# A change to a kernel

A Trainium2 kernel in Tile. Each change is traced through the code before it is run; then its result is given, and at the end why.

## The reference

~~~python
import math
import jax, jax.numpy as jnp
from jax import lax
import numpy as np
D_MODEL = 1024
BATCH = 1
SEQ = 1024
DEPTH = 1
CHUNK = 64
LEFT_CHUNKS = 8
BAND = (LEFT_CHUNKS + 1) * CHUNK
Q_BLOCK = 128
EPS = 1e-6
NEG = -1e30
A_HEADS = 8
A_HEAD_DIM = 64
A_WIDTH = A_HEADS * A_HEAD_DIM
REL_CLIP = 128
B_HEADS = 4
B_HEAD_DIM = 64
B_V_DIM = 2 * B_HEAD_DIM
B_QK_WIDTH = B_HEADS * 2 * B_HEAD_DIM
B_WIDTH = B_HEADS * B_V_DIM
T5_BUCKETS = 32
T5_MAX_DIST = 128
N_BRANCH = 2
D_FF = 2816
MIX_IN = 3 * A_WIDTH + 2 * B_QK_WIDTH + B_WIDTH + N_BRANCH * D_MODEL
SPLITS = list(np.cumsum([A_WIDTH, A_WIDTH, A_WIDTH, B_QK_WIDTH, B_QK_WIDTH, B_WIDTH]).tolist())
kernel_name = "hybrid_chunk_band_diff_attn_gated_macaron"
def rms_norm(x, g):
    xf = x.astype(jnp.float32)
    y = xf * lax.rsqrt(jnp.mean(xf * xf, axis=-1, keepdims=True) + EPS)
    return (y * g.astype(jnp.float32)).astype(x.dtype)
def swiglu_ffn(x, w_in, w_out):
    gate, up = jnp.split(x @ w_in, 2, axis=-1)
    return (jax.nn.silu(gate) * up) @ w_out
def t5_bucket(rel):
    nb = T5_BUCKETS // 2
    ret = jnp.where(rel > 0, nb, 0)
    n = jnp.abs(rel)
    max_exact = nb // 2
    nf = jnp.maximum(n, 1).astype(jnp.float32)
    large = max_exact + (jnp.log(nf / max_exact) / math.log(T5_MAX_DIST / max_exact)
                         * (nb - max_exact)).astype(jnp.int32)
    large = jnp.minimum(large, nb - 1)
    return ret + jnp.where(n < max_exact, n, large)
def chunked_band_attention(q, k, v, rel_table):
    b, s, h, d = q.shape
    nc = s // CHUNK
    qc = q.reshape(b, nc, CHUNK, h, d)
    pad = ((0, 0), (LEFT_CHUNKS * CHUNK, 0), (0, 0), (0, 0))
    kp = jnp.pad(k, pad).reshape(b, nc + LEFT_CHUNKS, CHUNK, h, d)
    vp = jnp.pad(v, pad).reshape(b, nc + LEFT_CHUNKS, CHUNK, h, d)
    kb = jnp.concatenate([kp[:, i:i + nc] for i in range(LEFT_CHUNKS + 1)], axis=2)
    vb = jnp.concatenate([vp[:, i:i + nc] for i in range(LEFT_CHUNKS + 1)], axis=2)
    sc = jnp.einsum('bcqhd,bckhd->bhcqk', qc, kb).astype(jnp.float32) * (d ** -0.5)
    qi = jnp.arange(CHUNK)[:, None]
    kj = jnp.arange(BAND)[None, :]
    rel = kj - LEFT_CHUNKS * CHUNK - qi
    bias = rel_table[:, jnp.clip(rel, -REL_CLIP, REL_CLIP) + REL_CLIP]
    sc = sc + bias[:, None].astype(jnp.float32)
    key_pos = (jnp.arange(nc)[:, None] - LEFT_CHUNKS) * CHUNK + jnp.arange(BAND)[None, :]
    sc = jnp.where((key_pos >= 0)[None, None, :, None, :], sc, NEG)
    p = jax.nn.softmax(sc, axis=-1).astype(v.dtype)
    o = jnp.einsum('bhcqk,bckhd->bcqhd', p, vb)
    return o.reshape(b, s, h * d)
def diff_attention(q, k, v, t5_table, lam, lambda_init, subln_g):
    b, s, h, _, d = q.shape
    nqb = s // Q_BLOCK
    qblocks = q.reshape(b, nqb, Q_BLOCK, h, 2, d).transpose(1, 0, 2, 3, 4, 5)
    key_pos = jnp.arange(s)
    key_chunk = key_pos // CHUNK
    scale = d ** -0.5
    def block(args):
        qblk, bi = args
        q_pos = bi * Q_BLOCK + jnp.arange(Q_BLOCK)
        sc = jnp.einsum('bqhrd,bkhrd->bhrqk', qblk, k).astype(jnp.float32) * scale
        bias = t5_table[:, t5_bucket(key_pos[None, :] - q_pos[:, None])]
        sc = sc + bias[None, :, None].astype(jnp.float32)
        allowed = key_chunk[None, :] <= (q_pos // CHUNK)[:, None]
        sc = jnp.where(allowed, sc, NEG)
        p = jax.nn.softmax(sc, axis=-1)
        attn = p[:, :, 0] - lam * p[:, :, 1]
        return jnp.einsum('bhqk,bkhe->bqhe', attn.astype(v.dtype), v)
    o = lax.map(block, (qblocks, jnp.arange(nqb)))
    o = o.transpose(1, 0, 2, 3, 4).reshape(b, s, h, 2 * d)
    o = rms_norm(o, subln_g) * (1.0 - lambda_init)
    return o.reshape(b, s, h * 2 * d)
def setup_inputs(seed: int = 0) -> dict:
    key = jax.random.key(seed)
    ks = jax.random.split(key, 24)
    def dense(k, shape, fan_in):
        return jax.random.normal(k, shape, jnp.float32) * (fan_in ** -0.5)
    def gain(k, shape):
        return 1.0 + 0.05 * jax.random.normal(k, shape, jnp.float32)
    L = DEPTH
    return {
        "x": jax.random.normal(ks[0], (BATCH, SEQ, D_MODEL), jnp.float32),
        "ffn1_norm": gain(ks[1], (L, D_MODEL)),
        "ffn1_w_in": dense(ks[2], (L, D_MODEL, 2 * D_FF), D_MODEL),
        "ffn1_w_out": dense(ks[3], (L, D_FF, D_MODEL), D_FF),
        "mix_norm": gain(ks[4], (L, D_MODEL)),
        "w_mix_in": dense(ks[5], (L, D_MODEL, MIX_IN), D_MODEL),
        "b_gate": 0.02 * jax.random.normal(ks[6], (L, N_BRANCH * D_MODEL), jnp.float32),
        "rel_bias_a": 0.1 * jax.random.normal(ks[7], (L, A_HEADS, 2 * REL_CLIP + 1), jnp.float32),
        "lambda_q1": 0.1 * jax.random.normal(ks[8], (L, B_HEAD_DIM), jnp.float32),
        "lambda_k1": 0.1 * jax.random.normal(ks[9], (L, B_HEAD_DIM), jnp.float32),
        "lambda_q2": 0.1 * jax.random.normal(ks[10], (L, B_HEAD_DIM), jnp.float32),
        "lambda_k2": 0.1 * jax.random.normal(ks[11], (L, B_HEAD_DIM), jnp.float32),
        "subln_g": gain(ks[12], (L, B_V_DIM)),
        "t5_bias": 0.1 * jax.random.normal(ks[13], (B_HEADS, T5_BUCKETS), jnp.float32),
        "w_branch_a": dense(ks[14], (L, A_WIDTH, D_MODEL), A_WIDTH),
        "w_branch_b": dense(ks[15], (L, B_WIDTH, D_MODEL), B_WIDTH),
        "w_o": dense(ks[16], (L, D_MODEL, D_MODEL), D_MODEL),
        "ffn2_norm": gain(ks[17], (L, D_MODEL)),
        "ffn2_w_in": dense(ks[18], (L, D_MODEL, 2 * D_FF), D_MODEL),
        "ffn2_w_out": dense(ks[19], (L, D_FF, D_MODEL), D_FF),
        "final_norm": gain(ks[20], (D_MODEL,)),
    }
def reference(x, ffn1_norm, ffn1_w_in, ffn1_w_out, mix_norm, w_mix_in, b_gate, rel_bias_a,
              lambda_q1, lambda_k1, lambda_q2, lambda_k2, subln_g, t5_bias,
              w_branch_a, w_branch_b, w_o, ffn2_norm, ffn2_w_in, ffn2_w_out, final_norm):
    b, s, _ = x.shape
    for li in range(DEPTH):
        x = x + 0.5 * swiglu_ffn(rms_norm(x, ffn1_norm[li]), ffn1_w_in[li], ffn1_w_out[li])
        u = rms_norm(x, mix_norm[li])
        proj = u @ w_mix_in[li]
        q_a, k_a, v_a, q_b, k_b, v_b, gate_logits = jnp.split(proj, SPLITS, axis=-1)
        y_a = chunked_band_attention(q_a.reshape(b, s, A_HEADS, A_HEAD_DIM),
                                     k_a.reshape(b, s, A_HEADS, A_HEAD_DIM),
                                     v_a.reshape(b, s, A_HEADS, A_HEAD_DIM),
                                     rel_bias_a[li])
        lambda_init = 0.8 - 0.6 * math.exp(-0.3 * li)
        lam = (jnp.exp(jnp.sum(lambda_q1[li].astype(jnp.float32) * lambda_k1[li].astype(jnp.float32)))
               - jnp.exp(jnp.sum(lambda_q2[li].astype(jnp.float32) * lambda_k2[li].astype(jnp.float32)))
               + lambda_init)
        y_b = diff_attention(q_b.reshape(b, s, B_HEADS, 2, B_HEAD_DIM),
                             k_b.reshape(b, s, B_HEADS, 2, B_HEAD_DIM),
                             v_b.reshape(b, s, B_HEADS, B_V_DIM),
                             t5_bias, lam, lambda_init, subln_g[li])
        g_a, g_b = jnp.split(jax.nn.sigmoid(gate_logits + b_gate[li]), 2, axis=-1)
        merged = g_a * (y_a @ w_branch_a[li]) + g_b * (y_b @ w_branch_b[li])
        x = x + merged @ w_o[li]
        x = x + 0.5 * swiglu_ffn(rms_norm(x, ffn2_norm[li]), ffn2_w_in[li], ffn2_w_out[li])
    return rms_norm(x, final_norm)
_drawn_inputs = setup_inputs
def setup_inputs(seed=0):
    import zlib
    import numpy as np
    out = dict(_drawn_inputs(seed))
    spreads = {}
    factors = {'b_gate': 8.0,
     'rel_bias_a': 8.0,
     'lambda_k1': 8.0,
     'lambda_q2': 8.0,
     'subln_g': 3.158,
     't5_bias': 2.675,
     'ffn2_norm': 3.146}
    for name, (base, spread) in spreads.items():
        noise = np.random.default_rng([zlib.crc32(name.encode()), seed]).standard_normal(out[name].shape)
        drawn = base * np.exp(spread * noise) if base else spread * noise
        out[name] = __import__('jax').numpy.asarray(drawn.astype(out[name].dtype))
    for name, factor in factors.items():
        out[name] = (out[name] * factor).astype(out[name].dtype)
    return out
~~~

## The kernel

This version passes the check below. Parts that the changes do not touch are left out, as marked.

~~~python
import math
from contextlib import ExitStack
import concourse.bass as bass
import concourse.tile as tile
from concourse import mybir
from concourse.masks import make_identity
from concourse._compat import with_exitstack
F32 = mybir.dt.float32
F32R = mybir.dt.float32r
AF = mybir.ActivationFunctionType
ALU = mybir.AluOpType
PSUM = bass.MemoryType.PSUM
DRAM = bass.MemoryType.DRAM
P = 128
S = 1024
D = 1024
NT = S // P
KT = D // P
HALF = 512
FF = 2816
NF = FF // P
NK = NF // 2
A_HEADS, A_DIM = 8, 64
B_HEADS, B_DIM = 4, 64
REL_CLIP = 128
EPS = 1e-6
BIG = 1e30
LAMBDA_INIT = 0.8 - 0.6 * math.exp(0.0)
QA, KA, VA, QB, KB, VB, GATE = 0, 512, 1024, 1536, 2048, 2560, 3072
# ... lines 30 to 32 left out
    (-7, -7, 7), (-6, -6, 6), (-5, -5, 5), (-4, -4, 4), (-3, -3, 3),
    (-2, -2, 2), (-1, -1, 1), (0, 0, 0), (1, 1, 17), (2, 2, 18), (3, 3, 19),
    (4, 4, 20), (5, 5, 21), (6, 6, 22), (7, 7, 23), (8, 11, 24),
    (12, 15, 25), (16, 22, 26), (23, 31, 27), (32, 45, 28), (46, 128, 29),
]
RAW, WU, TF, TT = 10, 10, 10, 3
WA = 640
EA = 768
WB = 1024
HEADS = 5
SKEW = 32
EB = 1152
@with_exitstack
def hybrid_layer_kernel(ctx, tc, x, ffn1_norm, ffn1_w_in, ffn1_w_out, mix_norm, w_mix_in,
                        b_gate, rel_bias_a, lambda_q1, lambda_k1, lambda_q2, lambda_k2,
                        subln_g, t5_bias, w_branch_a, w_branch_b, w_o, ffn2_norm,
                        ffn2_w_in, ffn2_w_out, final_norm, out):
    nc = tc.nc
    x, out = x[0], out[0]
    w_mix = w_mix_in[0]
    const = ctx.enter_context(tc.tile_pool(name="const", bufs=1))
    small = ctx.enter_context(tc.tile_pool(name="small", bufs=4))
    sb = ctx.enter_context(tc.tile_pool(name="sb", bufs=1))
    dram = ctx.enter_context(tc.tile_pool(name="dram", bufs=1, space=DRAM))
    def big(shape, name, dtype=F32R):
        return sb.tile(shape, dtype, tag="big", bufs=14, name=name)
    def raw_tile(shape, name="raw", dtype=F32):
        return sb.tile(shape, dtype, tag="raw", bufs=RAW, name=name)
    def unit(shape, name="unit"):
        return sb.tile(shape, F32R, tag="w", bufs=WU, name=name)
    def temp(shape, name="temp"):
        return sb.tile(shape, F32, tag="f", bufs=TF, name=name)
    def wtemp(shape, name, dtype=F32):
        return sb.tile(shape, dtype, tag="t", bufs=TT, name=name)
    def branch_unit(shape, name):
        return wtemp(shape, name, F32R)
    ident = const.tile([P, P], F32, name="ident")
    make_identity(nc, ident)
    junk = const.tile([P, D], mybir.dt.bfloat16, name="junk")
    neg_half = const.tile([P, 1], F32, name="neg_half")
    nc.vector.memset(neg_half, -0.5)
    def split(src, hi, lo, scale=None, on_pool=False):
        if scale is None:
            nc.scalar.copy(out=hi, in_=src)
        else:
            nc.scalar.activation(out=hi, in_=src, func=AF.Copy, scale=scale)
        h = hi.bitcast(F32)
        if scale is None:
            (nc.gpsimd if on_pool else nc.vector).tensor_tensor(out=lo, in0=src, in1=h, op=ALU.subtract)
        else:
            nc.vector.scalar_tensor_tensor(out=lo, in0=src, scalar=scale, in1=h,
                                           op0=ALU.mult, op1=ALU.subtract)
    def split_units(src, make=unit, on_pool=False):
        hi, lo = (make(list(src.shape), n) for n in ("whi", "wlo"))
        split(src, hi, lo, on_pool=on_pool)
        return hi, lo
    def add(out_, a, b, op=ALU.add):
        nc.vector.tensor_tensor(out=out_, in0=a, in1=b, op=op)
    def w_cols(w, c0, n, k0=0, nk=KT):
        return w.rearrange("(k p) f -> p k f", p=P)[:, k0:k0 + nk, c0:c0 + n]
    def load(src, tile_):
        nc.sync.dma_start(out=tile_, in_=src)
        return tile_
    def move(eng, dst, src):
        eng.dma_start(out=dst.bitcast(F32), in_=src.bitcast(F32))
    def mm3(ps, a, b, first, last, shared=False):
        nc.tensor.matmul(ps, a[0], b[0], start=first, stop=False, skip_group_check=shared)
        nc.tensor.matmul(ps, a[0], b[1], start=False, stop=False, skip_group_check=shared)
        nc.tensor.matmul(ps, a[1], b[0], start=False, stop=last, skip_group_check=shared)
    def load_gain(g, eng=nc.gpsimd):
        t = sb.tile([P, D], F32, tag="gain", bufs=1, name="gain")
        eng.dma_start(out=t, in_=g.partition_broadcast(P))
        return t
    def rsqrt(v, tag="r", bufs=4):
        r = small.tile([P, 1], F32, tag=tag, bufs=bufs, name="r")
        nc.gpsimd.tensor_tensor(out=r, in0=v, in1=neg_half, op=ALU.pow)
        return r
    def halves(xt):
        return [xt[:, :HALF], xt[:, HALF:]]
    def store_rows(dst, xt):
        for d in range(2):
            nc.sync.dma_start(out=dst[:, d * HALF:(d + 1) * HALF], in_=xt[d])
    PRODUCTS = (("A11", "B11", "q"), ("S1", "T1", "r"), ("A12", "B21", "s"), ("S2", "T2", "q"),
                ("S4", "B22", "r"), ("S3", "T3", "q"), ("A22", "N4", "q"))
    U_OPS = ("A11", "A12", "S1", "S2", "S3", "S4", "A22")
    def new_u(names):
        return {n: tuple(big([P, 4, HALF], f"{n}{c}") for c in "hl") for n in names}
    class Row:
        def __init__(self, x):
            self.x, self.ssq = x, small.tile([P, 2], F32, tag="rsq", bufs=10, name="rsq")
        def take(self, d=None):
            c = slice(0, D) if d is None else slice(d * HALF, (d + 1) * HALF)
            nc.scalar.activation(out=junk[:, :c.stop - c.start], in_=self.x[:, c], func=AF.Square, scale=D ** -0.5,
                                 accum_out=self.ssq[:, d or 0:(d or 0) + 1])
        def scale(self, gain):
            v = small.tile([P, 1], F32, tag="v", name="v")
            nc.vector.tensor_scalar(out=v, in0=self.ssq[:, 0:1], scalar1=EPS, scalar2=None, op0=ALU.add)
            nc.vector.scalar_tensor_tensor(out=self.x, in0=self.x, scalar=rsqrt(v), in1=gain,
                                           op0=ALU.mult, op1=ALU.mult)
        def take_right(self, gain):
            self.take(1)
            r = self.x[:, HALF:]
            add(r, r, gain[:, HALF:], ALU.mult)
        def scale_halves(self, gain):
            v = small.tile([P, 1], F32, tag="v", name="v")
            nc.vector.scalar_tensor_tensor(out=v, in0=self.ssq[:, 0:1], scalar=EPS, in1=self.ssq[:, 1:2],
                                           op0=ALU.add, op1=ALU.add)
            r = rsqrt(v)
            left, right = halves(self.x)
            nc.scalar.activation(out=right, in_=right, func=AF.Copy, scale=r)
            nc.vector.scalar_tensor_tensor(out=left, in0=left, scalar=r, in1=gain[:, :HALF],
                                           op0=ALU.mult, op1=ALU.mult)
    def put(u, name, t, rows, ps):
        tr = ps.tile([P, 4, P], F32, tag="tr", bufs=2, name="tr")
        for k in range(4):
            nc.tensor.transpose(tr[:, k, :], rows[:, k * P:(k + 1) * P], ident)
        split(tr, *(v[:, :, t * P:(t + 1) * P] for v in u[name]))
    def norm0(t, row0, u, ps):
        for d, name in enumerate(("A11", "A12")):
            put(u, name, t, halves(row0.x)[d], ps)
    def norm1a(t, row0, row1, u, ps):
        (a11, a12), (a21, a22) = halves(row0.x), halves(row1.x)
        s1 = temp([P, HALF], "s1")
        add(s1, a21, a22)
        add(a21, a11, a21, ALU.subtract)
        put(u, "S1", t, s1, ps)
        add(a11, s1, a11, ALU.subtract)
        add(a12, a12, a11, ALU.subtract)
        put(u, "S2", t, a11, ps)
        put(u, "S4", t, a12, ps)
    def norm1b(t, row1, u, ps):
        put(u, "S3", t, halves(row1.x)[0], ps)
        put(u, "A22", t, halves(row1.x)[1], ps)
    def weight_ops(blocks, shape):
        t = {}
        def diff(name, a, b):
            t[name] = wtemp(shape, name)
            add(t[name], a, b, ALU.subtract)
            return t[name]
        def get(name):
            if name == "T1":
                diff("T1", blocks["B12"], blocks["B11"])
            elif name == "T2":
                diff("T2", blocks["B22"], t["T1"])
            elif name == "T3":
                diff("T3", blocks["B22"], blocks["B12"])
            elif name == "N4":
                diff("N4", blocks["B21"], t["T2"])
            return split_units(t[name] if name in t else blocks[name])
        return get
    class Combine:
        def __init__(self, ps, shape, sink):
            self.ps, self.shape, self.sink, self.held, self.chains = ps, shape, sink, {}, {}
            self.spill = False
        def acc(self, m):
            name = "p" if self.spill and m == 0 else PRODUCTS[m][2]
            first = name not in self.chains
            if first:
                n = math.prod(self.shape[1:])
                full = self.ps.tile([P, HALF], F32, tag="mm", bufs=6, name="prod")[:, :n]
                self.chains[name] = (full if len(self.shape) == 2 else
                                     full.rearrange("p (a b) -> p a b", a=self.shape[1]))
            return self.chains[name], first
        def after(self, m, p):
            def hold(name):
                self.held[name] = temp(self.shape, name)
                nc.scalar.copy(out=self.held[name], in_=p)
            def give(name, th, blk):
                h = self.held[name]
                add(h, p, h)
                self.sink(th, blk, h)
# ... lines 204 to 222 left out
    def flush():
        while later:
            later.pop()()
    class Pair:
        def __init__(self, w, c1, c2, u, ps, sink, spill=False):
            self.w, self.c, self.u = w, (c1, c2), u
            self.sums = Combine(ps, [P, HALF], sink)
            self.todo = list(range(len(PRODUCTS)))
            self.spill = spill
            self.sums.spill = spill
        def product(self, m, get):
            an, bn, _ = PRODUCTS[m]
            w = get(bn)
            acc, first = self.sums.acc(m)
            for k in range(4):
                mm3(acc, [v[:, k, :] for v in w], [v[:, k, :] for v in self.u[an]],
                    first and k == 0, k == 3, not first)
            self.sums.after(m, acc)
        def load(self, n):
            return load(w_cols(self.w, self.c[n], P), raw_tile([P, KT, P]))
        def head(self):
            r1 = self.load(0)
            get = weight_ops({"B11": r1[:, :4], "B21": r1[:, 4:]}, [P, 4, P])
            for m in (0, 2):
                self.product(m, get)
                self.todo.remove(m)
        def rest(self):
            r1, r2 = (self.load(n) for n in range(2))
            get = weight_ops({"B11": r1[:, :4], "B21": r1[:, 4:], "B12": r2[:, :4], "B22": r2[:, 4:]},
                             [P, 4, P])
            for n, m in enumerate(self.todo[:-1]):
                self.product(m, get)
                if n == 0:
                    flush()
            later.append(lambda: self.product(self.todo[-1], get))
    def run_all(gen):
        for _ in gen:
            pass
    def ffn_in(w_in, u, ps, extra=None):
        silu, hid = [], {}
        def put(name, i, src):
            nc.sync.dma_start(out=h_ops[name][i], in_=src)
# ... lines 265 to 310 left out
    OUT = {"P1": ("A11", "B11", "q", 0, 0), "P2": ("A12", "B21", "s", 0, 0), "P3": ("S4", "B22", "r", 0, 1),
           "P4": ("A22", "N4", "q", 1, 0), "P5": ("S1", "T1", "r", 1, 1), "P6": ("S2", "T2", "q", 0, 1),
           "P7": ("S3", "T3", "q", 1, 1)}
    FFN_ORDER = ("P1", "P5", "P6", "P3", "P7", "P2", "P4")
    WO_ORDER = ("P1", "P2", "P6", "P5", "P3", "P7", "P4")
    FFN_LOADS = {(0, 0): (("B11", 0, 8),), (0, 1): (("B11", 8, 11), ("B12", 0, 4)),
# ... lines 317 to 319 left out
    WO_LOADS = {(0, 0): (("B11", 0, 4), ("B21", 0, 4), ("B12", 0, 4), ("B22", 0, 4))}
    def out_projection(w_out, operand, order, loads, scale, x_src, x_dst, ps,
# ... lines 322 to 327 left out
        def load_block(name, i0, i1):
            n = 2 if name == "B11" else 4
            for j0 in range(i0, i1, n):
                r = min(n, i1 - j0)
                b = raw_tile([P, 2, HALF], name) if n == 2 else big([P, 4, HALF], name, F32)
                nc.sync.dma_start(out=b[:, :r], in_=wv[int(name[1]) - 1][
                    :, j0:j0 + r, (int(name[2]) - 1) * HALF:int(name[2]) * HALF])
                for i in range(r):
                    blocks[name, j0 + i] = b[:, i, :]
# ... lines 337 to 349 left out
        def prepare(th, dh):
            for t in range(4):
                if th:
                    whole[t] = whole[t] or raw_tile([P, D], "xc")
                    rows[1][t] = halves(whole[t])
                elif t % 2 == 0 and rows[0][t][1 - dh] is None:
                    xu = big([P, 2, 2, HALF], "x", F32)
                    for n in range(4):
                        rows[0][t + n // 2][n % 2] = xu[:, n // 2, n % 2, :]
                load(x_src[4 * th + t][:, dh * HALF:(dh + 1) * HALF], rows[th][t][dh])
        for m, name in enumerate(order):
# ... lines 361 to 363 left out
            if first:
                banks[chain] = [ps.tile([P, HALF], F32, tag=tag, bufs=n, name="po") for tag, n in
# ... lines 366 to 393 left out
            if done:
                complete.add((th, dh))
                if th:
                    (mid if dh else late)(whole)
                elif (0, 1 - dh) in complete and not last:
                    early()
    def drams(n, shape, name, dtype=F32):
        return [dram.tile(shape, dtype, name=f"{name}{i}") for i in range(n)]
    def stored(name, i, c=slice(0, HALF)):
        if name != "A11":
            return load(h_ops[name][i][:, c], temp([P, c.stop - c.start], "ha"))
        if i % 4 == 0:
            stored.tile = big([P, 4, HALF], "ha", F32)
        return load(h_ops[name][i], stored.tile[:, i % 4, :])
    def renorm(x_dst, gain, u, ps, projection, extra_heads=0):
        row0, row1 = [], []
        def early():
            u.update(new_u(("A11", "A12")))
            for t in range(4):
                row0.append(Row(load(x_dst[t], raw_tile([P, D], "xt"))))
            for t in range(4):
                row0[t].take()
                row0[t].scale(gain)
                norm0(t, row0[t], u, ps)
        def mid(rows):
            for t in range(4):
                row1.append(Row(rows[t]))
                nc.sync.dma_start(out=x_dst[4 + t][:, HALF:], in_=rows[t][:, HALF:])
                row1[t].take_right(gain)
        def late(rows):
            u.update(new_u(("S1", "S2", "S4")))
            for t in range(4):
                nc.sync.dma_start(out=x_dst[4 + t][:, :HALF], in_=rows[t][:, :HALF])
                row1[t].take(0)
                row1[t].scale_halves(gain)
                for _ in range(1 + extra_heads * (t == 0)):
                    next(projection, None)
                norm1a(t, row0[t], row1[t], u, ps)
            next(projection, None)
            u.update(new_u(("S3", "A22")))
            for t in range(4):
                norm1b(t, row1[t], u, ps)
        return early, mid, late
    h_ops = {n: drams(NK, [P, HALF], f"h{n}") for n in U_OPS}
    x_part = drams(NT, [P, D], "xp")
    x_mid = drams(NT, [P, D], "xm")
    x_mix = drams(NT, [P, D], "xx")
    q_d = drams(8, [2, P, S], "q", F32R)
    k_d = drams(8, [2, P, S], "k", F32R)
    v_d = drams(2, [S, 2 * HALF], "v", F32R)
    g_d = drams(2 * KT, [P, S], "g")
    ta_d = drams(KT, [P, S], "ta")
    diag_a = dram.tile([A_HEADS, SKEW, EA], F32, name="diag_a")
    diag_b = dram.tile([B_HEADS, SKEW, EB], F32, name="diag_b")
    rows = lambda a: [a[t * P:(t + 1) * P, :] for t in range(NT)]
    gsub = const.tile([P, 1], F32, name="gsub")
    bg = const.tile([P, 16], F32, name="bg")
    neg_lam = const.tile([P, 1], F32, name="neg_lam")
    lams = []
    def setup(ps):
        def stage(shape, name):
            return sb.tile(shape, F32, tag="gain", bufs=1, name=name)
        def negate(dst, src):
            nc.gpsimd.tensor_scalar(out=dst, in0=src, scalar1=-1.0, scalar2=None, op0=ALU.mult)
        for q, k in ((lambda_q1, lambda_k1), (lambda_q2, lambda_k2)):
            qk = []
            for v in (q, k):
                vt = small.tile([P, B_DIM], F32, tag="lv", bufs=2, name="lv")
                nc.gpsimd.dma_start(out=vt, in_=v[0].partition_broadcast(P))
                qk.append(vt)
            dot = small.tile([P, 1], F32, tag="dot", name="dot")
            nc.vector.tensor_tensor_reduce(out=qk[0], in0=qk[0], in1=qk[1], scale=1.0, scalar=0.0,
                                           op0=ALU.mult, op1=ALU.add, accum_out=dot)
            lams.append(dot)
        nc.gpsimd.dma_start(out=gsub, in_=subln_g[0].rearrange("(p o) -> p o", o=1))
        nc.gpsimd.tensor_scalar(out=gsub, in0=gsub, scalar1=1.0 - LAMBDA_INIT, scalar2=None, op0=ALU.mult)
        bg_rows = stage([16, P], "bg_rows")
        nc.gpsimd.dma_start(out=bg_rows, in_=b_gate[0].rearrange("(j p) -> j p", p=P))
        trb = ps.tile([P, 4, P], F32, tag="tr", bufs=2, name="trb")
        nc.tensor.transpose(trb[:, 0, :16], bg_rows, ident[:16, :16])
        nc.vector.tensor_copy(out=bg, in_=trb[:, 0, :16])
        def spread(src, heads, n):
            return bass.AP(src.tensor, src.offset, [[n, heads], [0, P // heads], [1, n]])
        def write_rows(diag, heads, length, src, e0, e1):
            r = P // heads
            for c in range(SKEW // r):
                nc.gpsimd.dma_start(out=diag[:, c * r:(c + 1) * r, e0:e1], in_=src)
        yield
        ea = stage([P, EA], "ea")
        n_clip = EA - (2 * REL_CLIP + 1)
        nc.gpsimd.dma_start(out=ea[:, n_clip:], in_=spread(rel_bias_a[0], A_HEADS, 2 * REL_CLIP + 1))
        negate(ea[:, n_clip:], ea[:, n_clip:])
        nc.gpsimd.tensor_copy(out=ea[:, :n_clip], in_=ea[:, n_clip:n_clip + 1].to_broadcast([P, n_clip]))
        write_rows(diag_a, A_HEADS, EA, ea, 0, EA)
        yield
        tb = small.tile([P, 32], F32, tag="tb", bufs=1, name="tb")
        nc.gpsimd.dma_start(out=tb, in_=spread(t5_bias, B_HEADS, 32))
        for e0, e1 in ((0, EB - HALF), (EB - HALF, EB)):
            eb = stage([P, EB - HALF], "eb")
            for lo, hi, b in T5_RUNS:
                i0, i1 = max(lo + 1023, e0), min(hi + 1024, e1)
                if i0 < i1:
                    negate(eb[:, i0 - e0:i1 - e0], tb[:, b:b + 1].to_broadcast([P, i1 - i0]))
            write_rows(diag_b, B_HEADS, EB, eb[:, :e1 - e0], e0, e1)
            yield
    with tc.tile_pool(name="ps1", bufs=1, space=PSUM) as ps:
# ... lines 500 to 519 left out
        def project_v(br, c0):
# ... lines 521 to 524 left out
            def make_sink(a):
                def sink(th, blk, ap):
                    for s in range(2):
                        o = sb.tile([P, HALF], F32R, tag="f", bufs=TF, name="vo")
# ... lines 529 to 540 left out
            for ms in ((0, 1), (2, 3), (4, 5), (6,)):
                ops = {}
                for a in range(2):
                    for m in ms:
# ... lines 545 to 548 left out
                        for s in range(2):
                            c = slice((2 * a + s) * P, (2 * a + s + 1) * P)
                            for k in range(4):
                                mm3(acc[:, s, :], [v[:, k, c] for v in u2[an]],
                                    [v[:, k % 2, :] for v in ops[m][k // 2]],
                                    first and s == 0 and k == 0, k == 3, not (first and s == 0))
                        ch[a].after(m, acc)
        def qk_sink(n):
            def sink(th, blk, ap):
                hi = sb.tile([P, HALF], F32R, tag="f", bufs=TF, name="qkh")
                own = (th, blk) != (1, 0)
                lo = ap if own else temp([P, HALF], "qkl")
                split(ap, hi, lo, scale=-0.125 if blk == 0 else None)
                lo = lo.bitcast(F32R)
                for c, v in enumerate((hi, lo)):
                    move(nc.sync, (k_d if blk else q_d)[n][c, :, th * HALF:(th + 1) * HALF], v)
            return sink
        def gate_sink(j):
            def sink(th, blk, ap):
                dst = ap if (th, blk) != (1, 0) else temp([P, HALF], "sig")
                nc.scalar.activation(out=dst, in_=ap, func=AF.Sigmoid, bias=bg[:, KT * blk + j:KT * blk + j + 1])
                nc.sync.dma_start(out=g_d[KT * blk + j][:, th * HALF:(th + 1) * HALF], in_=dst)
            return sink
        def mixer_in():
            pairs = []
            for n in range(8):
                q0, k0 = (QA, KA) if n < 4 else (QB, KB)
                pairs.append(Pair(w_mix, q0 + (n % 4) * P, k0 + (n % 4) * P, u2, ps, qk_sink(n)))
            pairs += [Pair(w_mix, GATE + j * P, GATE + D + j * P, u2, ps, gate_sink(j), j < 2) for j in range(KT)]
            for p in pairs[8:15]:
                p.head()
                yield
            for n, p in enumerate(pairs[10:15] + pairs[8:10] + pairs[:8] + pairs[15:]):
                p.rest()
                if n in (10, 11):
                    flush()
                    project_v(n - 10, (VA, VB)[n - 10])
        gain = load_gain(mix_norm[0])
        mix = mixer_in()
        out_projection(ffn1_w_out[0], stored, FFN_ORDER, FFN_LOADS, 0.5, rows(x), x_mid, ps,
                       *renorm(x_mid, gain, u2, ps, mix, 2))
        run_all(mix)
        flush()
    ys = []
    with tc.tile_pool(name="ps2", bufs=1, space=PSUM) as ps:
        e1, e2 = (small.tile([P, 1], F32, tag="le", bufs=2, name="le") for _ in range(2))
        nc.scalar.activation(out=e1, in_=lams[0], func=AF.Exp)
        nc.scalar.activation(out=e2, in_=lams[1], func=AF.Exp)
        nc.vector.tensor_tensor(out=e2, in0=e2, in1=e1, op=ALU.subtract)
        nc.vector.tensor_scalar(out=neg_lam, in0=e2, scalar1=-LAMBDA_INIT, scalar2=None, op0=ALU.add)
        def load_qkv(n):
            qs, ks, kl = (big([P, 2, S], name) for name in ("qs", "ks", "kl"))
            for c in range(2):
                half = slice(64 * c, 64 * c + 64)
                move(nc.sync, qs[half], q_d[n][c].rearrange("(h p) s -> p h s", p=64))
                for v, kt in enumerate((ks, kl)):
                    move(nc.sync, kt[half], k_d[n][v].rearrange("(h p) s -> p h s", p=64))
            vt = big([P, NT, 256], "vt")
            move(nc.sync, vt, v_d[n // 4].rearrange("(t p) c -> p t c", p=P)[:, :, (n % 4) * 256:(n % 4 + 1) * 256])
            return qs, ks, kl, vt
        def scores(qkv, h, i, k0, w):
            qs, ks, kl, _ = qkv
            n = 1 if w <= HALF else 2
            wc = w // n
            sc = ps.tile([P, 2, HALF], F32, tag="sc", bufs=2, name="sc")
            c = slice(i * P, (i + 1) * P)
            for m in range(n):
                kc = slice(k0 + m * wc, k0 + (m + 1) * wc)
                nc.tensor.matmul(sc[:, m, :wc], qs[:, h, c], ks[:, h, kc], start=True, stop=False)
                nc.tensor.matmul(sc[:, m, :wc], qs[:, h, c], kl[:, h, kc], start=False, stop=True)
            return sc[:, :n, :wc], n
        def softmax(sc, n, nb, dst, rs):
            mn = small.tile([P, 1], F32, tag="mn", name="mn")
            d3 = dst.rearrange("p (n w) -> p n w", n=n)
            nc.vector.tensor_tensor_reduce(out=d3, in0=sc, in1=nb.rearrange("p (n w) -> p n w", n=n),
                                           scale=1.0, scalar=3e38, op0=ALU.add, op1=ALU.min, accum_out=mn)
            nc.scalar.activation(out=dst, in_=dst, func=AF.Exp, bias=mn, scale=-1.0, accum_out=rs)
        def transpose_p(blocks):
            pt = ps.tile([P, 4, P], F32, tag="pt", bufs=2, name="pt")
            for b, p in enumerate(blocks):
                nc.tensor.transpose(pt[:, b, :], p, ident)
            return split_units(pt[:, :len(blocks), :].rearrange("p b q -> p (b q)"))
        def bias_rows(dst, diag, h, length, w):
            nc.gpsimd.memset(dst[:64, w - 64:], BIG)
            if diag is diag_a:
                nc.gpsimd.memset(dst[64:, :64], BIG)
            for p in range(0, P, SKEW):
                c0, c1 = (0, w - 64) if p < 64 else (64 if diag is diag_a else 0, w)
                nc.sync.dma_start(out=dst[p:p + SKEW, c0:c1],
                                  in_=bass.AP(diag.tensor, diag.offset + h * SKEW * length + P - 1 - p + c0,
                                              [[length - 1, SKEW], [1, c1 - c0]]))
        def run(jobs, filler=None):
            live = []
            for step, job in enumerate(list(jobs) + [None] * 4):
                for g in [job] + live[::-1] if job else live[::-1]:
                    next(g, None)
                live = (live + [job] if job else live)[-4:]
        def jobs_a(pr):
            ctx_ = {}
            def job(sb_, h):
                if not ctx_:
                    ctx_["qkv"] = load_qkv(pr)
                    ctx_["y"] = big([P, 2, S], "y")
                    ys.append(ctx_["y"])
                    ctx_["nb"] = big([P, 2, S], "nb", F32)
                    for hh in range(2):
                        bias_rows(ctx_["nb"][:, hh, :WA], diag_a, 2 * pr + hh, EA, WA)
                qkv, y, nb = (ctx_[n] for n in ("qkv", "y", "nb"))
                vt = qkv[3]
                i0, i1 = 2 * sb_, 2 * sb_ + 1
                first = [max(0, i - 4) for i in (i0, i1)]
                slots = [(kb, s) for kb in range(first[1], i0 + 1) for s in range(2)]
                if first[0] < first[1]:
                    slots.append((first[0], 0))
                slots.append((i1, 1))
                pms = []
                for s, i in enumerate((i0, i1)):
                    w = (i - first[s] + 1) * P
                    sc, n = scores(qkv, h, i, first[s] * P, w)
                    pm = raw_tile([P, D], "pm")[:, :w]
                    rs = small.tile([P, 1], F32, tag="rs", name="rs")
                    softmax(sc, n, nb[:, h, WA - w:WA], pm, rs)
                    ri = small.tile([P, 1], F32, tag="ri", name="ri")
                    nc.vector.reciprocal(out=ri, in_=rs)
                    nc.gpsimd.tensor_tensor(out=pm, in0=pm, in1=ri.to_broadcast([P, w]), op=ALU.mult)
                    pms.append(pm)
                yield
                yield
                pts = []
                for u0 in range(0, len(slots), 4):
                    pts.append(transpose_p([pms[s][:, (kb - first[s]) * P:(kb - first[s] + 1) * P]
                                            for kb, s in slots[u0:u0 + 4]]))
                yield
                pv = ps.tile([P, 256], F32, tag="pv", bufs=2, name="pv")
                b = 0
                while b < len(slots):
                    kb, s = slots[b]
                    nq = 2 if b + 1 < len(slots) and slots[b + 1][0] == kb else 1
                    o = (b % 4) * P
                    for c in range(2):
                        nc.tensor.matmul(pv[:, s * P:(s + nq) * P], vt[:, kb, 128 * h:128 * h + 128],
                                         pts[b // 4][c][:, o:o + nq * P], start=(b == 0 and c == 0),
                                         stop=(b + nq == len(slots) and c == 1))
                    b += nq
                if h == 0:
                    ctx_["ysum"] = temp([P, 256], "ysum")
                ysum = ctx_["ysum"]
                rh, rl = slice(64 * h, 64 * h + 64), slice(64 - 64 * h, 128 - 64 * h)
                nc.scalar.copy(out=ysum[rh, :], in_=pv[rl, :])
                nc.vector.tensor_tensor(out=ysum[rh, :], in0=pv[rh, :], in1=ysum[rh, :], op=ALU.add)
                if h == 1:
                    c = slice(sb_ * 256, (sb_ + 1) * 256)
                    split(ysum, y[:, 0, c], y[:, 1, c], on_pool=True)
            return [job(sb_, h) for sb_ in range(4) for h in range(2)]
        def branch_a():
            for jj in range(KT // 2):
                wr = load(w_cols(w_branch_a[0], jj * 256, 256, 0, 4), sb.tile([P, 4, 256], F32, tag="gain", bufs=1, name="wa"))
                for j in (2 * jj, 2 * jj + 1):
                    w = split_units(wr[:, :, (j % 2) * P:(j % 2 + 1) * P], branch_unit)
                    for n in range(2):
                        c = slice(n * HALF, (n + 1) * HALF)
                        gl = load(g_d[j][:, c], temp([P, HALF], "gl"))
                        pb = ps.tile([P, HALF], F32, tag="pv", bufs=2, name="pb")
                        for k in range(4):
                            mm3(pb, [v[:, k, :] for v in w], [ys[k][:, v, c] for v in range(2)], k == 0, k == 3)
                        nc.vector.tensor_tensor(out=gl, in0=pb, in1=gl, op=ALU.mult)
                        nc.sync.dma_start(out=ta_d[j][:, c], in_=gl)
                        yield
        def jobs_b(hb, filler):
            ctx_ = {}
            def job(i):
                if not ctx_:
                    ctx_["qkv"] = load_qkv(4 + hb)
                    ctx_["y"] = big([P, 2, S], "y")
                    ys.append(ctx_["y"])
                    if hb % 2 == 0:
                        nbs.append(big([P, 2, S], "nb", F32))
                        for hh in range(2):
                            bias_rows(nbs[-1][:, hh, :], diag_b, hb + hh, EB, WB)
                    ctx_["nb"] = nbs[-1][:, hb % 2, :]
                qkv, y, nb = (ctx_[n] for n in ("qkv", "y", "nb"))
                vt = qkv[3]
                w = (i + 1) * P
                pr, rs = [], []
                for r in range(2):
                    sc, n = scores(qkv, r, i, 0, w)
                    pm = raw_tile([P, WB], "pm")[:, :w]
                    s_ = small.tile([P, 1], F32, tag="rs", name="rs")
                    softmax(sc, n, nb[:, WB - w:], pm, s_)
                    pr.append(pm)
                    rs.append(s_)
                r1, r2 = (small.tile([P, 1], F32, tag="ri", name="ri") for _ in range(2))
                nc.vector.reciprocal(out=r1, in_=rs[0])
                nc.vector.reciprocal(out=r2, in_=rs[1])
                nc.vector.scalar_tensor_tensor(out=r2, in0=r2, scalar=neg_lam, in1=rs[0],
                                               op0=ALU.mult, op1=ALU.mult)
                nc.vector.scalar_tensor_tensor(out=pr[0], in0=pr[1], scalar=r2, in1=pr[0],
                                               op0=ALU.mult, op1=ALU.add)
                yield
                yield
                pts = []
                for b0 in range(0, i + 1, 4):
                    pts.append(transpose_p([pr[0][:, b * P:(b + 1) * P] for b in range(b0, min(b0 + 4, i + 1))]))
                due[0] += 0.5
                while due[0] >= 1:
                    due[0] -= 1
                    next(filler, None)
                yield
                pv = ps.tile([P, 256], F32, tag="pv", bufs=2, name="pv")
                for kb in range(i + 1):
                    c = slice((kb % 4) * P, (kb % 4 + 1) * P)
                    pt = pts[kb // 4]
                    nc.tensor.matmul(pv, pt[0][:, c], vt[:, kb, :], start=kb == 0, stop=False)
                    nc.tensor.matmul(pv[:, 0:P], pt[1][:, c], vt[:, kb, 0:P], start=False, stop=kb == i)
                o1 = temp([P, P], "o1")
                nc.scalar.activation(out=o1, in_=pv[:, P:], func=AF.Copy, scale=r1)
                o2 = temp([P, P], "o2")
                nc.scalar.activation(out=o2, in_=pv[:, :P], func=AF.Copy, scale=r1)
                nc.gpsimd.tensor_tensor(out=o1, in0=o1, in1=o2, op=ALU.add)
                sq = temp([P, P], "sq")
                v = small.tile([P, 1], F32, tag="v", name="v")
                nc.vector.tensor_tensor_reduce(out=sq, in0=o1, in1=o1, scale=1.0 / P, scalar=EPS,
                                               op0=ALU.mult, op1=ALU.add, accum_out=v)
                dg = small.tile([P, P], F32, tag="dg", bufs=2, name="dg")
                nc.gpsimd.tensor_tensor(out=dg, in0=ident, in1=rsqrt(v).to_broadcast([P, P]), op=ALU.mult)
                yield
                tr = ps.tile([P, 4, P], F32, tag="pt", bufs=2, name="try")
                nc.tensor.matmul(tr[:, 0, :], o1, dg, start=True, stop=True)
                c = slice(i * P, (i + 1) * P)
                split(tr[:, 0, :], y[:, 0, c], y[:, 1, c], scale=gsub)
            return [job(i) for i in range(NT)]
        jobs, nbs = [], []
        for pr in range(4):
            jobs += jobs_a(pr)
        filler = branch_a()
        due = [0]
        for hb in range(4):
            jobs += jobs_b(hb, filler)
        run(jobs)
        for _ in filler:
            pass
    with tc.tile_pool(name="ps3", bufs=1, space=PSUM) as ps:
        mo = {n: big([P, 4, HALF], f"m{n}", F32) for n in U_OPS}
        for jj in range(KT // 2):
            wr = load(w_cols(w_branch_b[0], jj * 256, 256, 0, 4), raw_tile([P, 4, 256]))
            for odd in range(2):
                j = 2 * jj + odd
                w = split_units(wr[:, :, odd * P:(odd + 1) * P], branch_unit)
                for th in range(2):
                    c = slice(th * HALF, (th + 1) * HALF)
                    gl = load(g_d[KT + j][:, c], temp([P, HALF], "gl"))
                    ta = load(ta_d[j][:, c], temp([P, HALF], "tA"))
                    pb = ps.tile([P, HALF], F32, tag="mm", bufs=6, name="pb")
                    for k in range(4):
                        mm3(pb, [v[:, k, :] for v in w], [ys[4 + k][:, v, c] for v in range(2)], k == 0, k == 3)
                    nc.vector.tensor_tensor(out=gl, in0=pb, in1=gl, op=ALU.mult)
                    if (odd, th) == (0, 1):
                        a21 = ta
                    else:
                        m = mo["A12" if odd and not th else "A22" if odd else "A11"][:, jj, :]
                    add(a21 if (odd, th) == (0, 1) else m, gl, ta)
            a11, a12, a22, s1, s2, s3, s4 = (mo[n][:, jj, :] for n in ("A11", "A12", "A22", "S1", "S2", "S3", "S4"))
            add(s1, a21, a22)
# ... lines 812 to 816 left out
        ffn2 = ffn_in(ffn2_w_in[0], u3, ps)
        out_projection(w_o[0], lambda n, i, c=slice(0, HALF): mo[n][:, i, c], WO_ORDER, WO_LOADS, 1.0, x_mid, x_mix, ps,
                       *renorm(x_mix, gain, u3, ps, ffn2))
        run_all(ffn2)
        gain_f = load_gain(final_norm)
        def finish2(t, row):
            nc.sync.dma_start(out=out[t * P:(t + 1) * P, :], in_=row.x)
        row1 = []
        def early2():
            for t in range(4):
                row = Row(load(x_part[t], raw_tile([P, D], "xt")))
                row.take()
                row.scale(gain_f)
                finish2(t, row)
        def mid2(rows):
            for t in range(4):
                row1.append(Row(rows[t]))
                row1[t].take_right(gain_f)
        def late2(rows):
            for t in range(4):
                row1[t].take(0)
                row1[t].scale_halves(gain_f)
                finish2(4 + t, row1[t])
        out_projection(ffn2_w_out[0], stored, FFN_ORDER, FFN_LOADS, 0.5, x_mix, x_part, ps,
                       early2, mid2, late2, True)
_INS = ['x', 'ffn1_norm', 'ffn1_w_in', 'ffn1_w_out', 'mix_norm', 'w_mix_in', 'b_gate', 'rel_bias_a',
        'lambda_q1', 'lambda_k1', 'lambda_q2', 'lambda_k2', 'subln_g', 't5_bias', 'w_branch_a',
        'w_branch_b', 'w_o', 'ffn2_norm', 'ffn2_w_in', 'ffn2_w_out', 'final_norm']
_OUTS = [((1, S, D), 'float32')]
def kernel(**inputs):
# ... lines 847 to 853 left out
    for name in _INS:
        a = _np.ascontiguousarray(inputs[name])
        arrays[f"in_{name}_dram"] = a
        args.append(nc.dram_tensor(f"in_{name}_dram", a.shape, _mybir.dt.from_np(a.dtype), kind="ExternalInput").ap())
    for i, (shape, dtype) in enumerate(_OUTS):
        dt = _mybir.dt.from_np(_np.dtype(dtype))
        args.append(nc.dram_tensor(f"out_{i}_dram", shape, dt, kind="ExternalOutput").ap())
# ... lines 861 to 866 left out
~~~

## The check

Each version is built for the chip and then run in the instruction-level simulator with its race detector on. The run must end, and the outputs must be finite and agree with the reference within bounds. A version can fail by a data race, a semaphore race, a deadlock, NaN or inf, wrong values, a read of memory that it has not written, or a refusal by the build. The simulator fills memory that was never written with NaN and refuses most reads of bytes that still belong to an earlier tile. Tile gives a tile its slot at its first write; tiles of one tag take their slots in the order in which the code first writes them, while other ready work may be reordered; a deadlock over slots is found when the kernel is built.

## Change 1, to the kernel above

~~~diff
--- before.py
+++ after.py
@@ -39,6 +39,7 @@
 WA = 640
 EA = 768
 WB = 1024
+MIX = [n * 12 // 32 for n in range(32)] + [16]
 HEADS = 5
 SKEW = 32
 EB = 1152
@@ -443,6 +444,7 @@
     v_d = drams(2, [S, 2 * HALF], "v", F32R)
     g_d = drams(2 * KT, [P, S], "g")
     ta_d = drams(KT, [P, S], "ta")
+    y_d = drams(7, [P, 2, S], "y", F32R)
     diag_a = dram.tile([A_HEADS, SKEW, EA], F32, name="diag_a")
     diag_b = dram.tile([B_HEADS, SKEW, EB], F32, name="diag_b")
     rows = lambda a: [a[t * P:(t + 1) * P, :] for t in range(NT)]
@@ -589,7 +591,7 @@
                        *renorm(x_mid, gain, u2, ps, mix, 2))
         run_all(mix)
         flush()
-    ys = []
+    ys, last_y = [], []
     with tc.tile_pool(name="ps2", bufs=1, space=PSUM) as ps:
         e1, e2 = (small.tile([P, 1], F32, tag="le", bufs=2, name="le") for _ in range(2))
         nc.scalar.activation(out=e1, in_=lams[0], func=AF.Exp)
@@ -637,23 +639,24 @@
                 nc.sync.dma_start(out=dst[p:p + SKEW, c0:c1],
                                   in_=bass.AP(diag.tensor, diag.offset + h * SKEW * length + P - 1 - p + c0,
                                               [[length - 1, SKEW], [1, c1 - c0]]))
-        def run(jobs, filler=None):
+        def run(jobs):
             live = []
-            for step, job in enumerate(list(jobs) + [None] * 4):
+            for job in list(jobs) + [None] * 4:
+                if callable(job):
+                    job()
+                    continue
                 for g in [job] + live[::-1] if job else live[::-1]:
                     next(g, None)
                 live = (live + [job] if job else live)[-4:]
         def jobs_a(pr):
             ctx_ = {}
+            def begin():
+                ctx_["nb"] = big([P, 2, S], "nb", F32)
+                for hh in range(2):
+                    bias_rows(ctx_["nb"][:, hh, :WA], diag_a, 2 * pr + hh, EA, WA)
+                ctx_["qkv"] = load_qkv(pr)
             def job(sb_, h):
-                if not ctx_:
-                    ctx_["qkv"] = load_qkv(pr)
-                    ctx_["y"] = big([P, 2, S], "y")
-                    ys.append(ctx_["y"])
-                    ctx_["nb"] = big([P, 2, S], "nb", F32)
-                    for hh in range(2):
-                        bias_rows(ctx_["nb"][:, hh, :WA], diag_a, 2 * pr + hh, EA, WA)
-                qkv, y, nb = (ctx_[n] for n in ("qkv", "y", "nb"))
+                qkv, nb = (ctx_[n] for n in ("qkv", "nb"))
                 vt = qkv[3]
                 i0, i1 = 2 * sb_, 2 * sb_ + 1
                 first = [max(0, i - 4) for i in (i0, i1)]
@@ -697,9 +700,13 @@
                 nc.scalar.copy(out=ysum[rh, :], in_=pv[rl, :])
                 nc.vector.tensor_tensor(out=ysum[rh, :], in0=pv[rh, :], in1=ysum[rh, :], op=ALU.add)
                 if h == 1:
-                    c = slice(sb_ * 256, (sb_ + 1) * 256)
-                    split(ysum, y[:, 0, c], y[:, 1, c], on_pool=True)
-            return [job(sb_, h) for sb_ in range(4) for h in range(2)]
+                    y = sb.tile([P, 2, 256], F32R, tag="f", bufs=TF, name="ya")
+                    split(ysum, y[:, 0, :], y[:, 1, :], on_pool=True)
+                    move(nc.sync, y_d[pr][:, :, sb_ * 256:(sb_ + 1) * 256], y)
+            return begin, [job(sb_, h) for sb_ in range(4) for h in range(2)]
+        def load_y(n):
+            ys.append(big([P, 2, S], "y"))
+            move(nc.sync, ys[-1], y_d[n])
         def branch_a():
             for jj in range(KT // 2):
                 wr = load(w_cols(w_branch_a[0], jj * 256, 256, 0, 4), sb.tile([P, 4, 256], F32, tag="gain", bufs=1, name="wa"))
@@ -716,17 +723,15 @@
                         yield
         def jobs_b(hb, filler):
             ctx_ = {}
+            def begin():
+                if hb % 2 == 0:
+                    nbs.append(big([P, 2, S], "nb", F32))
+                    for hh in range(2):
+                        bias_rows(nbs[-1][:, hh, :], diag_b, hb + hh, EB, WB)
+                ctx_["nb"] = nbs[-1][:, hb % 2, :]
+                ctx_["qkv"] = load_qkv(4 + hb)
             def job(i):
-                if not ctx_:
-                    ctx_["qkv"] = load_qkv(4 + hb)
-                    ctx_["y"] = big([P, 2, S], "y")
-                    ys.append(ctx_["y"])
-                    if hb % 2 == 0:
-                        nbs.append(big([P, 2, S], "nb", F32))
-                        for hh in range(2):
-                            bias_rows(nbs[-1][:, hh, :], diag_b, hb + hh, EB, WB)
-                    ctx_["nb"] = nbs[-1][:, hb % 2, :]
-                qkv, y, nb = (ctx_[n] for n in ("qkv", "y", "nb"))
+                qkv, nb = (ctx_[n] for n in ("qkv", "nb"))
                 vt = qkv[3]
                 w = (i + 1) * P
                 pr, rs = [], []
@@ -749,9 +754,7 @@
                 pts = []
                 for b0 in range(0, i + 1, 4):
                     pts.append(transpose_p([pr[0][:, b * P:(b + 1) * P] for b in range(b0, min(b0 + 4, i + 1))]))
-                due[0] += 0.5
-                while due[0] >= 1:
-                    due[0] -= 1
+                if hb > 1:
                     next(filler, None)
                 yield
                 pv = ps.tile([P, 256], F32, tag="pv", bufs=2, name="pv")
@@ -775,16 +778,32 @@
                 tr = ps.tile([P, 4, P], F32, tag="pt", bufs=2, name="try")
                 nc.tensor.matmul(tr[:, 0, :], o1, dg, start=True, stop=True)
                 c = slice(i * P, (i + 1) * P)
-                split(tr[:, 0, :], y[:, 0, c], y[:, 1, c], scale=gsub)
-            return [job(i) for i in range(NT)]
-        jobs, nbs = [], []
+                if hb == 3:
+                    if i == 0:
+                        last_y.append(big([P, 2, S], "y"))
+                    y = last_y[0][:, :, c]
+                else:
+                    y = sb.tile([P, 2, P], F32R, tag="f", bufs=TF, name="yb")
+                split(tr[:, 0, :], y[:, 0, :], y[:, 1, :], scale=gsub)
+                if hb < 3:
+                    move(nc.sync, y_d[4 + hb][:, :, c], y)
+            return begin, [job(i) for i in range(NT)]
+        nbs = []
+        filler = branch_a()
+        a, b = [jobs_a(pr) for pr in range(4)], [jobs_b(hb, filler) for hb in range(4)]
+        loads = {(0, 0): (a[0], b[0]), (0, 4): (a[1],), (1, 0): (b[1],), (1, 4): (a[2],), (2, 4): (a[3],), (3, 2): (b[2],)}
+        jobs, mixed = [], b[0][1] + b[1][1]
         for pr in range(4):
-            jobs += jobs_a(pr)
-        filler = branch_a()
-        due = [0]
-        for hb in range(4):
-            jobs += jobs_b(hb, filler)
+            for n, job in enumerate(a[pr][1]):
+                jobs += [l[0] for l in loads.get((pr, n), ())] + [job]
+                done = 8 * pr + n + 1
+                want = MIX[done]
+                while 16 - len(mixed) < want:
+                    jobs.append(mixed.pop(0))
+        jobs += [lambda n=n: load_y(n) for n in range(4)] + b[2][1][:2] + [b[3][0]] + b[2][1][2:]
+        jobs += b[3][1][:4] + [lambda n=n: load_y(n) for n in range(4, 7)] + b[3][1][4:]
         run(jobs)
+        ys.extend(last_y)
         for _ in filler:
             pass
     with tc.tile_pool(name="ps3", bufs=1, space=PSUM) as ps:
~~~

### Trace

1. The hunks in order.
- `MIX`: 33 integers saying how many mixed B jobs follow each A job.
- `y_d`: 7 DRAM tiles `[P, 2, S]` in F32R.
- `ys, last_y`: two lists.
- `run`: callables are executed in place, generators are pipelined.
- `jobs_a`: `begin` makes `nb` and qkv (5 tiles of tag "big"); `ya` (tag "f") goes to `y_d[pr]`.
- `load_y`: one "big" tile read back from `y_d[n]`.
- `jobs_b`: `begin` makes 5 or 4 "big" tiles; the filler advances only for `hb > 1`; `yb` (tag "f") or `last_y` ("big") receives the result.
- Schedule: the `loads` dictionary, `mixed`, and the tail list.

2. `MIX` by hand. `MIX[1] = 0`, `MIX[3] = 1`, `MIX[22] = 8`, `MIX[24] = 9`, `MIX[31] = 11`, `MIX[32] = 16`. `done` runs from 1 to 32, so the index stays in range. `mixed` starts with 16 jobs; the loop `while 16 - len(mixed) < want` empties it exactly at `done = 32`, appending the last five B1 jobs there.

3. Does every job find its context? `job` reads `ctx_["qkv"]` at its first `next`. B0 begins at (0,0), and its first job follows `done = 3`. B1 begins at (1,0), and its first job follows `done = 24`. B2 begins at (3,2) and runs in the tail; B3's `begin` stands after two B2 jobs. `begin` for B1 takes `nbs[-1]` while only B0's table exists; B3 takes it after B2 appended the second. Generators are not callable, so `callable(job)` separates the two kinds, and `None` falls through to the drain as before. Every name resolves.

4. Slots of "big", 14 in all, in code order.
- (0,0): A0 5 + B0 5 = 10.
- (0,4): A1 asks for 5 and 4 are free. Its `vt` waits for one A0 tile. Jobs (0,4) to (0,7) and the mixed B0 jobs create no "big" tile, so A0's scores finish and free `nb` and `qs`.
- (1,0): B1 asks for 4. With A0 gone the total is A1 5 + B0 5 + B1 4 = 14.
- (1,4): A2 asks for 5 with none free. A1's `nb`, `qs`, `ks`, `kl` free after the scores of (1,7), and its `vt` after that job's product; neither needs A2.

5. Later slots.
- (2,4): A3 asks for 5. B0's last job is placed at `done = 22` and releases four qkv tiles; the shared `nbs[0]` stays for B1. A2's end gives the fifth.
- (3,2): A3 5 + B1 4 + `nbs[0]` = 10, so B2 gets four at once and its `vt` waits for A3 or B1.
- `load_y(0..3)` with B2's `vt` take A3's five: B1 5 + B2 5 + 4 = 14.
- B3's four take what B1 leaves.
- `load_y(4..6)` and `last_y` bring it, once B2's qkv are gone, to `nbs[1]` 1 + B3 4 + 7 + 1 = 13.

At each wait the holder's remaining work needs no later "big" tile, so no circle forms. Since ready work may pass a waiting first write, a stalled load does not keep the stores to `y_d` from being scheduled.

6. Can `load_y` be traced before its writer? An A job needs four `next` calls, a B job five. A3's last job is followed by five B1 jobs, so its `move(nc.sync, y_d[pr]...)` is issued three steps later, before `load_y(0)`. B2's last job stands four steps before `load_y(4..6)`, because `b[3][1][:4]` lies between. In the fourth of these steps `[job] + live[::-1]` advances the oldest generator last, which is B2's job 7 in its fifth stage, the one with `move(nc.sync, y_d[4 + hb]...)`. The lambda comes after that step. B1's jobs ended long before. The margin for `y_d[6]` is zero steps but sufficient. Sharing one queue does not by itself order this load after the store; Tile tracks the DRAM tile from write to read and supplies the semaphore wait.

7. Coverage of `y_d`. A writes columns `sb_ * 256` for `sb_` 0 to 3, both planes; B writes eight blocks of 128. Every byte of `[P, 2, S]` is written before being loaded. `load_y(0..3)`, then `load_y(4..6)`, then `ys.extend(last_y)` give indices 0 to 7 as `ys[k]` and `ys[4 + k]` expect. `last_y` is made at B3 job 0's fifth stage, during B3 job 4's step, hence after `load_y(6)`; the eight jobs fill its eight blocks.

8. Does the filler read `ys` too early? Its first `next` is in B2 job 0's third stage, after the four `load_y` calls were traced. It yields 4·2·2 = 16 times, and B2 and B3 make 16 calls; the remaining loop only ends it. `pb` needs `ys[0..3]`, whose slots and data come from finished A work, so it waits on nothing behind itself.

9. Tag "f", 10 slots. `[P, 2, 256]` is 2048 bytes per partition, equal to `[P, HALF]`, so slots do not grow. `ysum` lives from an h = 0 product to the h = 1 product, with a mixed B job possibly between; then `o1`, `o2`, `sq`, `yb` and `ya` are live. A handful at once, below 10. Two A jobs of one pair never share a stage in a step, so `ctx_["ysum"]` still holds the right tile.

10. Tags shared by mixed jobs. "w" has 10: a full A job makes 6 (10 slots, three groups), B at most 4. A beside A asks 12, where the last pair waits for the earlier A's product; that product needs `pv`, `vt` and `ysum`, none behind the wait. A beside B asks 10. "ri" has 4: only B's `r1` lasts to the fourth stage, and A jobs in between release theirs in the first stage. "raw" holds at most six `pm` from three stages, of 10. "dg" overlaps in two adjacent B jobs, matching its two slots; A makes none, so its product does not depend on it.

11. Operand legality. `split(ysum, ..., on_pool=True)` has GpSimd read `ysum` and `hi` and write `lo`, all SBUF; the Trainium skill forbids that engine PSUM, and none is touched. `split(tr[:, 0, :], ...)` reads PSUM on ScalarE and VectorE with SBUF outputs. The moves are SBUF to DRAM and back with equal shapes, bitcast to F32 on both sides, so no cast arises on the sync queue, where the skill's DMA page would refuse one. F32R data coming back through DRAM keeps its rounded bits, as `move(nc.sync, vt, ...)` already relies on.

12. Is the bias ready for B0's earlier `begin`? `diag_b` is written by `setup`, in the `ps1` part, whose draining lines are left out; `begin` is still traced after all of that block, so its trace position relative to `setup` stays safe. Removed code: `due`, `ctx_["y"]` and the `filler` parameter of `run` have no remaining readers.

13. Weighing. No certain fault was found. The riskiest new access is the read of `y_d[6]` by `load_y(6)`, closed by `b[3][1][:4]` giving B2's last job its fifth stage first. Next is the full "big" tag at (1,4), closed by A1 needing no further tile. A pass is forecast, with slot ordering in the build the remaining doubt.

Verdict before the run: it passes the check (chance of passing: 86 in 100).

### Result

The version passed the check.

## Why change 1 passed

A near version produced NaN or inf:

~~~text
NonfiniteError: y3_220 has 65536 nan elements, 25%
~~~

From that version to this one:

~~~diff
--- before.py
+++ after.py
@@ -40,5 +40,5 @@
 EA = 768
 WB = 1024
-MIX = [0] + [min(16, (n * 8 + 6) // 13 if n <= 13 else 8 + (8 * (n - 13)) // 19) for n in range(1, 33)]
+MIX = [n * 12 // 32 for n in range(32)] + [16]
 HEADS = 5
 SKEW = 32
~~~

The place most easily broken is the DRAM round trip. `load_y` is a plain callable, which `run` executes on the spot, while the stores to `y_d` come out of pipelined generators. An A job stores only in its fourth `next`. Tile can order a read only behind a write already issued, so a load placed too early reads a tile not yet written. That rule comes from the code and the message.

The near version shows this. Its table gives 15 at index 31 and 16 at index 32, so one B job followed the last A job before `load_y(0)` to `load_y(3)`. That A job had received two of its four `next` calls, and `move(nc.sync, y_d[pr][:, :, sb_ * 256:(sb_ + 1) * 256], y)` for the last block had not been issued. The message fits: `y3` is the name that `drams` gives `y_d[3]`, and 65536 is 128·2·256, one of four blocks of 262144, hence 25%. The block before it had its four calls by then.

In the passing version `MIX[31]` is 11 and the appended `[16]` puts five B1 jobs after the last A job. Its store is issued on the third of them. For `y_d[6]`, `b[3][1][:4]` supplies exactly the four later calls needed.

On a chip. No chip run of this version is shown, and a pass in the simulator leaves that open.

The trace in hindsight. The forecast was right. Step 6 decided it: it counted four calls for an A job and five for a B job and set them against the position of each `load_y`. A load traced before its tile's last store is the near version's fault, though the trace did not single out the `MIX` ending as the guard when weighing.

Step 1 is false where it says `MIX` holds "how many mixed B jobs follow each A job". The entries are running totals: `MIX[32]` is 16 while five jobs follow, 16 minus 11. Step 2 used them correctly.

The result settles the doubt about "big" slots and the build. Step 12 rested partly on left-out lines about draining `setup`, and the "handful" of "f" tiles in step 9 was not counted out.

To carry over. When a change sends results through DRAM and a schedule of generators decides when the store is issued, count the `next` calls the last producer has received before the load is traced, and recount whenever the table that spaces the jobs changes.
